# A change to a kernel

A Trainium2 kernel in raw Bass. Each change is traced through the code before it is run; then its result is given, and at the end why.

## The inputs

From the reference program:

~~~python
D_MODEL = 1024
BATCH = 1
SEQ = 1024
DEPTH = 1
DEC_BATCH = 8
DEC_SEQ = 4
PAST_LEN = 8192
PAGE_SIZE = 128
MIX_WIDTH = D_MODEL
POOL_WIDTH = MIX_WIDTH // 2
CONV_WIDTH = MIX_WIDTH - POOL_WIDTH
POOL_WINDOWS = (2, 4, 8, 16)
N_POOL_GROUPS = len(POOL_WINDOWS)
POOL_GROUP = POOL_WIDTH // N_POOL_GROUPS
POOL_STATE = max(POOL_WINDOWS) - 1
CONV_KERNEL = 31
CONV_STATE = CONV_KERNEL - 1
N_IN = POOL_WIDTH + 2 * CONV_WIDTH
PEER_HEADS = 8
PEER_KEY_DIM = 256
PEER_HALF = PEER_KEY_DIM // 2
N_KEYS = 128
N_EXPERTS = N_KEYS * N_KEYS
PEER_TOPK = 16
PEER_BLOCK = 128
N_MOD = 6
EPS = 1e-6
kernel_name = 'hybrid_pool_conformer_peer_adaln_step'
_drawn_inputs = setup_inputs
def setup_inputs(seed: int = 0) -> dict:
    key = jax.random.key(seed)
    ks = jax.random.split(key, 24)
    f32 = jnp.float32
    nrm = lambda k, shp, s: (jax.random.normal(k, shp, f32) * s).astype(f32)
    D = D_MODEL
    return {
        'x_prompt': nrm(ks[0], (BATCH, SEQ, D), 1.0),
        'x_sample': nrm(ks[1], (DEC_BATCH, DEC_SEQ, D), 1.0),
        'state_pool': nrm(ks[2], (DEPTH, DEC_BATCH, POOL_STATE, POOL_WIDTH), 1.0),
        'state_conv': nrm(ks[3], (DEPTH, DEC_BATCH, CONV_STATE, CONV_WIDTH), 0.5),
        'c_prompt': nrm(ks[4], (BATCH, D), 1.0),
        'c_sample': nrm(ks[5], (DEC_BATCH, D), 1.0),
        'w_ada': nrm(ks[6], (DEPTH, D, N_MOD * D), 0.5 * D ** -0.5),
        'b_ada': nrm(ks[7], (DEPTH, N_MOD * D), 0.02),
        'g_norm1': 1.0 + nrm(ks[8], (DEPTH, D), 0.05),
        'g_norm2': 1.0 + nrm(ks[9], (DEPTH, D), 0.05),
        'w_in': nrm(ks[10], (DEPTH, D, N_IN), D ** -0.5),
        'b_in': nrm(ks[11], (DEPTH, N_IN), 0.02),
        'w_pool': nrm(ks[12], (DEPTH, N_POOL_GROUPS, POOL_GROUP, POOL_GROUP), POOL_GROUP ** -0.5),
        'pool_scale': 1.0 + nrm(ks[13], (DEPTH, POOL_WIDTH), 0.1),
        'conv_w': nrm(ks[14], (DEPTH, CONV_KERNEL, 1, CONV_WIDTH), CONV_KERNEL ** -0.5),
        'conv_b': nrm(ks[15], (DEPTH, CONV_WIDTH), 0.02),
        'ln_g': 1.0 + nrm(ks[16], (DEPTH, CONV_WIDTH), 0.05),
        'ln_b': nrm(ks[17], (DEPTH, CONV_WIDTH), 0.02),
        'w_out': nrm(ks[18], (DEPTH, MIX_WIDTH, D), MIX_WIDTH ** -0.5),
        'b_out': nrm(ks[19], (DEPTH, D), 0.02),
        'w_query': nrm(ks[20], (DEPTH, D, PEER_HEADS * PEER_KEY_DIM), D ** -0.5),
        'sub_keys': nrm(ks[21], (DEPTH, PEER_HEADS, 2, N_KEYS, PEER_HALF), PEER_HALF ** -0.5),
        'u_table': nrm(ks[22], (DEPTH, N_EXPERTS, D), D ** -0.5),
        'v_table': nrm(ks[23], (DEPTH, N_EXPERTS, D), PEER_HEADS ** -0.5),
        'g_final': 1.0 + nrm(jax.random.fold_in(key, 99), (D,), 0.05),
    }
def setup_inputs(seed=0):
    import zlib
    import numpy as np
    out = dict(_drawn_inputs(seed))
    spreads = {}
    factors = {'g_norm2': 4.178,
     'b_in': 2.816,
     'pool_scale': 2.735,
     'conv_b': 8.0,
     'ln_g': 6.482,
     'ln_b': 21.447,
     'b_out': 6.887}
    for name, (base, spread) in spreads.items():
        noise = np.random.default_rng([zlib.crc32(name.encode()), seed]).standard_normal(out[name].shape)
        drawn = base * np.exp(spread * noise) if base else spread * noise
        out[name] = __import__('jax').numpy.asarray(drawn.astype(out[name].dtype))
    for name, factor in factors.items():
        out[name] = (out[name] * factor).astype(out[name].dtype)
    return out
~~~

## The kernel

This version passes the check below. Parts that the changes do not touch are left out, as marked.

~~~python
from contextlib import ExitStack
import concourse.bass as bass
from concourse import mybir
F32 = mybir.dt.float32
U32 = mybir.dt.uint32
ALU = mybir.AluOpType
ACT = mybir.ActivationFunctionType
AX = mybir.AxisListType.X
P = 128
D = 1024
KC = D // P
T = 1024
# ... lines 13 to 15 left out
S = NS * TS
# ... lines 17 to 30 left out
NCH = P // CH
# ... lines 32 to 34 left out
PARTS = 4
PK = H * K // PARTS
PIECES = 6
# ... lines 38 to 52 left out
def group_tiles(g):
    out = [("in", g, m, h) for m in range(3) for h in range(2)]
    out += [("out", g, n, i, h) for n in range(len(PASSES[g])) for i in range(2) for h in range(2)]
    return out + [("q", g, q, h) for q in range(PARTS) for h in range(2)]
# ... lines 57 to 74 left out
SCORES += [(part, b) for bs in GROUPS[1:] for part in range(PARTS) for b in bs]
SCORE_NO = {x: i for i, x in enumerate(SCORES)}
TOPS = [(part, b) for b in range(NB + 1) for part in range(PARTS)]
TOP_NO = {x: i for i, x in enumerate(TOPS)}
def query_steps(g):
    out = []
    for part in range(PARTS):
# ... lines 82 to 85 left out
        out.append(("s", part, bs[-1]))
# ... lines 87 to 89 left out
def top_steps(todo):
    out = []
    for i, x in enumerate(todo):
        was = todo[i - 1:i]
        out += [("top", *x, j) for j in range(first_piece(x[1]), 1)] + [("exp", *w) for w in was]
        out += [("top", *x, j) for j in range(max(1, first_piece(x[1])), 3)] + [("nrm", *w) for w in was]
        half = [(w[1], w[0] // 2) for w in was if w[0] % 2 and w != (1, SB)]
        out += [("turn", *h) for h in half] + [("top", *x, 3)] + [("turned", *h) for h in half] + [("top", *x, 4), ("top", *x, 5)]
    b = todo[-1][1]
    return out + [("gap", 1), ("exp", *todo[-1]), ("turn", b, 1), ("gap", 1), ("nrm", *todo[-1]), ("gap", 1), ("turned", b, 1)]
def mixer_steps(g):
# ... lines 101 to 110 left out
    for n, bl in enumerate(PASSES[g]):
# ... lines 112 to 114 left out
        for b in bl:
            if b != SB:
                out += [("gap", 1), ("norm", b)]
        out += [("gap", 2)] + [("turn2", b) for b in bl if b != SB]
        if SB in bl:
            out += [("gap", 3), ("norm", SB), ("gap", 2), ("turn2", SB)]
# ... lines 121 to 123 left out
def lay_out():
    slots = [[] for _ in range((NB + 1) * NCH)]
    load = [0] * len(slots)
    scored = {}
    def cost(i):
        if i[0] in COST_BLOCK:
            return COST_BLOCK[i[0]] * sum(rows(b) for b in GROUPS[i[1]]) / P
        return COST.get(i[0], 0) / (2 if i[0] == "q" and i[2] == SB else 1)
    def fill(items, at, room):
        last = at
        for i in items:
            if i[0] == "gap":
                at = max(at, last + i[1])
                continue
            if i[0] == "s":
                at = max(at, scored.get("last", 0) + 2)
            while load[at] >= (9 if at < LAG else room):
                if LAG <= at < NCH:
                    load[at + 1] += load[at] - room
                at += 1
            slots[at].append(i)
            load[at] += cost(i)
            last = at
            if i[0] == "s":
                scored["last"], scored[i[1:]] = at, at + 1
                for h in range(2):
                    slots[at + h].append(("best", *i[1:], h))
        return at
    def spread(items, s0, s1):
        n = sum(1 for i in items if i[0] == "top")
        at, last = float(s0), s0
        for i in items:
            if i[0] == "gap":
                at = max(at, last + i[1])
                continue
            if i[0] == "top" and i[3] == first_piece(i[2]) and i[1:3] in scored:
                at = max(at, scored[i[1:3]] + 1)
            last = int(at)
            if i[0] == "turn" and (last - V_LAG) % LAG > LAG - 5:
                last = at = last + LAG - (last - V_LAG) % LAG
            slots[last].append(i)
            if i[0] == "top":
                step, left = max(s1 - at, 1) / n, PIECES - 1 - i[3]
                if i[1] == 0 and left:
                    step = min(step, max(NCH * i[2] - 4 - at, 0) / left) if i[2] else step
                at += step
                n -= 1
        return last
    at = 5
    for g in range(1, NG):
        steps = mixer_steps(g) + [("gap", 1)] + query_steps(g)
# ... lines 175 to 182 stand in the diff
    return slots
def build(nc, x_prompt, x_sample, state_pool, state_conv, c_prompt, c_sample, w_ada, b_ada, g_norm1, g_norm2,
          w_in, b_in, w_pool, pool_scale, conv_w, conv_b, ln_g, ln_b, w_out, b_out, w_query, sub_keys,
          u_table, v_table, g_final, y_prompt, y_sample, pool_prompt, conv_prompt, pool_sample, conv_sample):
    x1_dram = nc.dram_tensor("x1_scratch", [NT, D], F32, kind="Internal").ap()
    h2_dram = nc.dram_tensor("h2_scratch", [NB + 1, P, D], F32, kind="Internal").ap()
    mod_dram = nc.dram_tensor("mod_scratch", [12, P, P], F32, kind="Internal").ap()
    with ExitStack() as ctx:
        def sb(name, shape, dt=F32):
            return ctx.enter_context(nc.sbuf_tensor(name, shape, dt))
        def sem(name):
            return ctx.enter_context(nc.semaphore(name))
        ps = [ctx.enter_context(nc.psum_tensor(f"bank{i}", [P, HALF], F32)) for i in range(8)]
        acc = ps[0:2]
        PAIR = ((2, 3), (4, 5))
        PROJ = (4, 5, 2, 3)
        ident = sb("ident", [P, P])
        mean_w = sb("mean_w", [P, P])
        ones1 = sb("ones1", [1, P])
        eps_c = sb("eps_c", [P, 1])
        sel = sb("sel", [P, S])
        iota = sb("iota", [P, K])
        inv = sb("inv", [P, G, 16])
        par = sb("par", [P, 36])
        bi, cb, lg, lb, psc, g1t = (par[:, a:z] for a, z in ((0, 12), (12, 16), (16, 20), (20, 24), (24, 28), (28, 36)))
        cw = sb("cw", [P, CK, G])
        modt = sb("modt", [P, 2, KC, NR])
        keyt = sb("keyt", [P, 2 * H, NKEY])
        wpn = sb("wpn", [P, G, P])
        wpw = sb("wpw", [P, G, P])
        gt1 = sb("gt1", [P, D])
        mod2 = sb("mod2", [P, 4, D])
        S2, A2, GT2 = range(3)
        gfin = mod2[:, 3]
        wring = sb("wring", [P, 2, HK, HALF])
        hbuf = sb("hbuf", [P, KC * MAXN])
        h1t = hbuf[:, :].rearrange("p (k n) -> p k n", k=KC)
        sq, rs = h1t[:, 0:G], h1t[:, G]
        bout = hbuf[0:1, KC * MAXN - D:KC * MAXN]
        mixt = sb("mixt", [P, 2 * G, MAXN])
        h2t = [hbuf[:, i * D:(i + 1) * D].rearrange("p (k t) -> p k t", k=KC) for i in range(3)]
        h2t.append(hbuf[:, 3 * D:3 * D + KC * S].rearrange("p (k t) -> p k t", k=KC))
        st_out = hbuf[0:S, 0:4 * GW].rearrange("p (s n) -> p s n", s=4)
        new_rows = hbuf[:, 4 * GW:4 * GW + 2 * G * S].rearrange("p (a g t) -> p a g t", a=2, g=G)
        BX = PS - 1
        box_a = mixt[:, 0:G, 0:BX + MAXP]
        box_b = hbuf[:, 0:3 * (BX + MAXP)].rearrange("p (g n) -> p g n", g=3)
        BS0, BS1 = 3 * (BX + MAXP), 3 * (BX + MAXP) + G * NS * (BX + TS)
        box_as = hbuf[:, BS0:BS1].rearrange("p (g b n) -> p g b n", g=G, b=NS)
        box_bs = hbuf[:, BS1:BS1 + 3 * NS * (BX + TS)].rearrange("p (g b n) -> p g b n", g=3, b=NS)
        zc = sb("zc", [P, G, CS + MAXP])
# ... lines 234 to 248 left out
        tops = sb("tops", [P, PARTS, 2, 4 * K])
# ... lines 250 to 261 left out
        gate = sb("gate", [P, RING, H, K])
# ... lines 263 to 270 left out
        s_two = dring[:, :, :].rearrange("p (i a) k -> p i a k", i=2)
        act_x = sb("act_x", [P, 2, 4, XW])
        xflat = act_x[:, :, :, :].rearrange("p a j c -> p (a j c)")
        bada = xflat[:, 0:12 * P].rearrange("p (n c) -> p n c", n=12)
        g2q = xflat[:, 12 * P:14 * P].rearrange("p (n c) -> p n c", n=2)
        more = [v_ring[:, 2 * i:2 * i + 2, :].rearrange("p a (b n) -> p (a b) n", n=HALF) for i in range(2)]
        ct = y[:, 0:KC * S].rearrange("p (k r) -> p k r", k=KC)
        modst = y[:, KC * S:KC * S + 2 * P].rearrange("p (n c) -> p n c", n=2)
        more += [r[:, a:a + 2, :].rearrange("p a (b n) -> p (a b) n", n=HALF) for r, a in ((u_ring, 0), (u_ring, 2), (u_ring, 4), (v_ring, 4))]
        more += [s_mem[:, :, :, :].rearrange("p s a m -> p s (a m)")]
        more += [m.rearrange("p a (b n) -> p (a b) n", n=HALF) for m in (h2[:, :, :], mod2[:, GT2:GT2 + 2, :])]
        places = [wring[:, 0], wring[:, 1]] + more
        krow = v_ring[:, 4:6, :].rearrange("p a (b k) -> p (a b) k", k=P)
        s0 = v_ring[:, 4:6, :].rearrange("p a (b c k) -> p (a b) c k", b=2, k=P)
        diag0 = u_ring[:, :, :].rearrange("p a (b k) -> p (a b) k", k=P)
        csil, prow, cwrow = h2[0:NR, 1, :], h2[0:36, 0, 0:P], h2[0:CK * G, 0, P:2 * P]
        sprow, scrow = xr[0:NS * PS, 1, 0:GW], xr[0:NS * CS // 2, 0, :].rearrange("p (h n) -> p h n", h=2)
        def diag_at(g, c, j):
            d = c * CK + j
            if g == 0:
                d %= DIAGS0
                return diag0[:, d] if d < 32 else dring[:, d - 32]
            return dring[:, d % 8]
        NQ = 8
        DIAGS0 = 40
        PE_CONV = 1
        def batch_no(g, c, q):
            return (g * G + c - (G - PE_CONV if g else 0)) * NQ + q
        def batch_freed(g, c, q):
            if g == 0:
                first = c * CK + q * 4
                last = min(first + 4, (c + 1) * CK) - 1
                if last < DIAGS0:
                    return 0
                return (last - DIAGS0) // CK * NQ + (last - DIAGS0) % CK // 4 + 1
            first = c * CK + q * 4
            last = min(first + 4, (c + 1) * CK) - 1
            if last < 8:
                return batch_no(g, 0, 0)
            return batch_no(g, (last - 8) // CK, (last - 8) % CK // 4) + 1
        c_in, par_in, wp_in, key_in, bada_in, g2_in, gfin_in = (
            sem(n) for n in ("c_in", "par_in", "wp_in", "key_in", "bada_in", "g2_in", "gfin_in"))
        w_at = [sem(f"w_at{i}") for i in range(len(places))]
        xr_in = [sem(f"xr_in{i}") for i in range(2)]
        bout0_in, gt1_in, mod2_in = (sem(n) for n in ("bout0_in", "gt1_in", "mod2_in"))
        bout_in, gt1s_in, mod2s_in, gt2_in, h2_in, y_in = (
            sem(n) for n in ("bout_in", "gt1s_in", "mod2s_in", "gt2_in", "h2_in", "y_in"))
        u_in = [sem(f"u_in{i}") for i in range(NU)]
        v_in = [sem(f"v_in{i}") for i in range(NV)]
        mod_stored = [sem(f"mod_stored{i}") for i in range(2)]
        mod_last = sem("mod_last")
# ... lines 322 to 327 stand in the diff
        bada_zero, x_zero = sem("bada_zero"), sem("x_zero")
        xss, xstd, xn_ready, xt_ps, xt_taken, xs_ready = (
            sem(n) for n in ("xss", "xstd", "xn_ready", "xt_ps", "xt_taken", "xs_ready"))
        proj_ps, sig_ready, glu_done, hp_ready = (sem(n) for n in ("proj_ps", "sig_ready", "glu_done", "hp_ready"))
        diag_ready, diag_used, conv_taken, box_ready, pool_ps, pool_taken, head_ready = (
            sem(n) for n in ("diag_ready", "diag_used", "conv_taken", "box_ready", "pool_ps", "pool_taken", "head_ready"))
        mean_ps, xc_ready, sq_ready, var_ps, lnstd_ready, yn_ready, cm_ready = (
            sem(n) for n in ("mean_ps", "xc_ready", "sq_ready", "var_ps", "lnstd_ready", "yn_ready", "cm_ready"))
        zs_ps, zs_ready, new_ready, st_ps, st_ready = (sem(n) for n in ("zs_ps", "zs_ready", "new_ready", "st_ps", "st_ready"))
        mix_ps, x1_ready, ss_done, std_done, h2_ready, h2_ps, h2t_ready = (
            sem(n) for n in ("mix_ps", "x1_ready", "ss_done", "std_done", "h2_ready", "h2_ps", "h2t_ready"))
        out_used, q_used, q_ps, qt_ready, s_ps, s_taken, s_used, top_ready, exp_ready, found = (
            sem(n) for n in ("out_used", "q_used", "q_ps", "qt_ready", "s_ps", "s_taken", "s_used", "top_ready", "exp_ready", "found"))
        eidt_ps, eidt_ready, fold_ready, s0_used = sem("eidt_ps"), sem("eidt_ready"), sem("fold_ready"), sem("s0_used")
        u_free, v_free, gel_ready, act_ready, act_ps, act_taken, x_ready, acc_free, fin_ss, fin_std, y_ready = (
            sem(n) for n in ("u_free", "v_free", "gel_ready", "act_ready", "act_ps", "act_taken", "x_ready", "acc_free", "fin_ss", "fin_std", "y_ready"))
        steps = lay_out()
        DVE_LAG = 1
        SPREAD_AT = (0, 1)
        turned = [sum(1 for s_ in range(V_LAG + LAG * i) for step in steps[s_] if step[0] == "turn") for i in range(2 * NB)]
        turned.append(2 * NB + 1)
        def halves(s):
            return min(max((s - V_LAG) // LAG + 1, 0), 2 * NB)
        def v_chunk(s):
            return divmod(s - V_LAG, NCH) if 0 <= s - V_LAG < NB * NCH else None
        def s_at(part, b):
            return s_two[:, SCORE_NO[part, b] % 2] if b > 1 else s_mem[:, part] if b else s0[:, part]
        TOP_MEM = {2: 4, 3: 0, 4: 1, 5: 2, 6: 3, 7: 4, SB: 0}
        def best(part, b):
            if b < 2:
                return sv[:, :, :], si[:, :, :]
            q = TOP_MEM[b]
            m = tops[:, part] if q == 4 else s_mem[:, q].rearrange("p a m -> p (a m)").rearrange("p (r v k) -> p r v k", r=PARTS, v=2)[:, part]
            return m[:, 0].rearrange("p (a k) -> p a k", a=4), m[:, 1].bitcast(U32).rearrange("p (a k) -> p a k", a=4)
        def norm_tile(b):
            return h2[:, b] if b < 2 else xr_at("x1", b)[0:rows(b)]
        def cols(b):
            i = GROUPS[GROUP_OF[b]].index(b)
            return i * P, rows(b)
        def h2_cols(b):
            return h2t[3] if b == SB else h2t[GROUPS[GROUP_OF[b]].index(b)]
        def pair(b):
            return PAIR[GROUPS[GROUP_OF[b]].index(b) % 2]
        def q_bank(b):
            return ps[2 + GROUPS[GROUP_OF[b]].index(b)]
        def prompt_cols(g):
            return P * sum(1 for b in GROUPS[g] if b < NB)
        def all_cols(g):
            return sum(rows(b) for b in GROUPS[g])
        def tile_used(i):
            t = TILES[i]
# ... lines 379 to 393 left out
        for s_, todo in enumerate(steps):
            for step in todo:
# ... lines 396 to 398 left out
                elif kind == "x":
                    transfers[s_].append(("xr", XNO["x", step[1]] + 2))
                elif kind == "in" and step[2:] == (2, 1, G - 1):
                    transfers[s_].append(("bout", step[1]))
                elif kind == "add":
                    transfers[s_ + 1].append(("x1", step[1]))
                    if step[1] == LAST:
                        transfers[s_ + 1].append(("gt1",))
                elif kind == "norm":
                    transfers[s_ + 2].append(("h2", step[1]))
                    if step[1] == LAST:
                        transfers[s_ + 2].append(("mod2",))
                elif kind == "turn2" and step[1] < LAST:
                    transfers[s_ + 1].append(("xr", XNO["x1", step[1]] + 2))
                elif kind == "state_out":
                    transfers[s_ + 1].append(("state", step[1]))
        transfers[12].append(("mod",))
# ... lines 416 to 556 left out
                    xr_load(3)
                elif i == TILE_NO["q", 0, 2, 1]:
                    x1_store(0)
                    x1_store(1)
                    xr_load(4)
                    xr_load(5)
            sp.dma_start(pool_sample[0, :, 0:PS - TS, :], state_pool[0, :, TS:PS, :]).then_inc(st_stored, 16)
            sp.dma_start(conv_sample[0, :, 0:CS - TS, :], state_conv[0, :, TS:CS, :]).then_inc(st_stored, 16)
            for s, todo in enumerate(transfers):
                for t in todo:
                    if t[0] == "xr":
                        xr_load(t[1])
                    elif t[0] == "bout":
                        bout_load(t[1])
                    elif t[0] == "x1":
                        x1_store(t[1])
                    elif t[0] == "h2":
                        h2_store(t[1])
                    elif t[0] == "state":
                        state_store(t[1])
                    elif t[0] == "gt1":
                        sample_gt1()
                    elif t[0] == "mod2":
                        sample_mod2()
                    elif t[0] == "mod":
                        last_modulations()
                p = s // NCH
                if s % NCH == NCH - 2 and 0 < p < NB:
                    h2_load(p + 1)
                if s % NCH == V_LAG + 3 and 0 < p < NB:
                    y_store(p - 1)
                    y_load(p)
            y_store(LAST)
            sp.wait_ge(x1_stored[SB % 2], 16 * (SB // 2 + 1))
            for j in range(TS):
                sp.dma_start(y[j * S:j * S + NS, :], x1_dram[T:NT, :].rearrange("(r j) d -> j r d", j=TS)[j]).then_inc(y_in, 16)
                sp.dma_start(mod2[j * S:j * S + NS, GT2].rearrange("p (n j c) -> p n j c", n=2, j=4),
                             mod_dram[10:12].rearrange("n (j q) c -> q n j c", q=S)[1:NR]).then_inc(gt2_in, 16)
            sp.wait_ge(y_ready, NB + 1)
            for j in range(TS):
                sp.dma_start(y_sample[:, j, :], y[j * S:j * S + NS, :]).then_inc(y_stored, 16)
            sp.wait_ge(y_stored, NB * 16 + TS * 16)
            sp.wait_ge(st_stored, 16 * (4 + 2 * NS))
        @block.gpsimd
        def _(pool):
            pool.memset(bada[:, :, :], 0.0)
            pool.memset(g2q[:, :, :], 0.0)
            pool.drain().then_inc(bada_zero, 1)
            pool.memset(ident[:, :], 0.0)
            pool.drain()
# ... lines 607 to 614 stand in the diff
            pool.memset(sel[:, :], 0.0)
            pool.memset(act_w[:, :], 0.0)
            for g, w in enumerate(WIN):
                for t in range(16):
                    pool.memset(inv[:, g, t:t + 1], w / min(t + 1, w))
            for k in range(K):
                pool.memset(iota[:, k:k + 1], float(k))
            for q in range(4):
                pool.drain()
                pool.affine_select(out=sel[:, :], in_=sel[:, :], compare_op=ALU.not_equal, fill=1.0, base=-q * S,
                                   pattern=[[-1, S]], channel_multiplier=1)
            pool.drain().then_inc(const_ready, 1)
            def first_boxes():
                pool.wait_ge(hp_ready, G)
                a, b, z, n = box_a, box_b, zp, BX + prompt_cols(0)
                pool.tensor_tensor(a[:, :, 0:n], z[:, :, 1:n + 1], z[:, :, 0:n], ALU.add)
                pool.drain()
                pool.tensor_tensor(b[:, :, 2:n], a[:, 1:4, 2:n], a[:, 1:4, 0:n - 2], ALU.add)
                pool.drain()
                pool.tensor_tensor(a[:, 2:4, 6:n], b[:, 1:3, 6:n], b[:, 1:3, 2:n - 4], ALU.add)
                pool.drain()
                pool.tensor_tensor(b[:, 2:3, 14:n], a[:, 3:4, 14:n], a[:, 3:4, 6:n - 8], ALU.add)
                pool.drain()
                for w, k in ((box_a, 0), (box_b, 1)):
                    m = w[:, 0:3:2, BX:BX + 16]
                    last = pool.tensor_tensor(m, m, inv[:, k:k + 3:2, :], ALU.mult)
                last.then_inc(box_ready, 1)
            pool.wait_ge(proj_ps, projected_at(0, 2, G - 1))
            pool.dma_start(bout, b_out).then_inc(bout0_in, 16)
            first_boxes()
            for n in range(4, 10):
                pool.wait_ge(mod_taken, n + 1)
                pool.dma_start(mod_dram[n], modst[:, n % 2]).then_inc(mod_stored[n % 2], 16)
                if n % 2:
                    for i in range(2):
                        pool.wait_ge(mod_stored[i], 16 * (n // 2 - 1))
                    out, ready = {5: (gt1[:, :], gt1_in), 7: (mod2[:, S2], mod2_in), 9: (mod2[:, A2], mod2_in)}[n]
                    mod_row(pool, out, n // 2, 0, P, ready)
            def u_fetch(b, k):
                n = b * P + k
                if k % PK == 0:
                    if b < NB:
                        pool.wait_ge(found, TOP_NO[k // PK, b] + 1)
                    else:
                        pool.wait_ge(fold_ready, 1)
                if n >= NU:
                    pool.wait_ge(u_free, n - NU + 1)
                col = eid[:, b % RING, k:k + 1] if b < NB else eids[:, k:k + 1]
                pool.indirect_dma_start(u_ring[:, n % NU], None, u_table[0], bass.IndirectOffsetOnAxis(ap=col, axis=0)
                                        ).then_inc(u_in[n % NU], 16)
# ... lines 665 to 700 left out
        def _(act):
            act.wait_ge(c_in, 32)
            act.activation(csil, csil, ACT.Silu).then_inc(csil_ready, 1)
            def diagonals(g, c, q):
                if g == NG - 1 and c == 0 and q == 0:
                    act.wait_ge(s_used, PARTS * len(GROUPS[1]))
# ... lines 707 to 784 left out
            def take_scores(part, b):
                act.wait_ge(s_ps, SCORE_NO[part, b] + 1)
                if SCORE_NO[part, b] >= 2 * PARTS + 2:
                    act.wait_ge(s_used, SCORE_NO[part, b] - 2 * PARTS - 1)
# ... lines 789 to 807 left out
            def spread(b, i):
                act.wait_ge(act_taken, 2 * b + i // 2 + 1)
                if b == 0 and i == 0:
                    act.wait_ge(x_zero, 1)
                n = b * P + S * i
                if n >= 2 * S:
                    act.wait_ge(v_free, n - S)
                spots = act_x[:, i % 2, :, XB:XB + 8 * S].rearrange("p j (r c) -> p j r c", c=S)
                if b < NB:
                    src = actt[:, :].rearrange("p (j a q) -> p j a q", j=4, a=2)[:, :, :, 8 * (i % 2):8 * (i % 2) + 8]
                    act.activation(spots[0:HK2, :, :, 0], src[0:HK2, :, 0], ACT.Copy)
                    act.activation(spots[HK2:P, :, :, 16], src[HK2:P, :, 1], ACT.Copy).then_inc(x_ready, 1)
                else:
                    act.activation(spots[HK2:P, :, :, 16], spots[HK2:P, :, :, 17], ACT.Copy)
                    act.activation(spots[:, :, :, 0], actt[:, 0:S].rearrange("p (r j) -> p j r", j=TS), ACT.Copy).then_inc(x_ready, 1)
# ... lines 823 to 872 left out
            for part, b in SCORES[:2 * PARTS]:
# ... lines 874 to 878 left out
            for p in range(NB + 1):
                for c in range(NCH):
                    if v_chunk(p * NCH + c):
# ... lines 882 to 885 left out
                        if i in SPREAD_AT:
                            spread(b, 2 * h + SPREAD_AT.index(i))
                    if p == NB and c == NSG + 2:
                        take_weights(NB, 0)
                        spread(NB, 0)
# ... lines 891 to 896 left out
                    for step in steps[p * NCH + c]:
# ... lines 898 to 926 left out
                        elif kind == "norm":
# ... lines 928 to 938 left out
                        elif kind == "exp":
# ... lines 940 to 944 left out
        def _(dve):
# ... lines 946 to 1002 left out
            def boxes(g):
                dve.wait_ge(hp_ready, g * G + G)
                todo = [(box_a, box_b, zp, BX + prompt_cols(g))]
                if SB in GROUPS[g]:
                    todo.append((box_as, box_bs, zps, BX + TS))
# ... lines 1008 to 1060 left out
            def norm(b):
                n = rows(b)
                x, h = xr_at("x1", b)[0:n], norm_tile(b)
                if b < NB:
                    dve.wait_ge(mod2_in, 16 * 2)
                else:
                    dve.wait_ge(mod2s_in, 16 * NS * 2)
                if b >= 2:
                    dve.wait_ge(x1_stored[b % 2], 16 * (b // 2 + 1))
                dve.wait_ge(std_done, b + 1)
                r = nst[0:n, b % 2, 2:3]
                dve.reciprocal(r, nst[0:n, b % 2, 1:2])
                dve.drain()
                dve.scalar_tensor_tensor(out=h, in0=x, scalar=r, in1=mod2[0:n, A2], op0=ALU.mult, op1=ALU.mult)
                dve.drain()
                dve.tensor_tensor(h, h, mod2[0:n, S2], ALU.add).then_inc(h2_ready, 1)
                dve.drain()
# ... lines 1078 to 1111 left out
            def piece(part, b, i):
# ... lines 1113 to 1120 left out
                elif i == 2:
                    if b < 2:
                        key_top(part, b, 3)
                    if (part, b) == (PARTS - 1, 0):
# ... lines 1125 to 1181 left out
            def weigh(b, h):
                if b < NB:
                    dve.wait_ge(gel_ready, PARTS * b + 2 * h + 2)
# ... lines 1185 to 1189 left out
                else:
                    dve.wait_ge(gel_ready, PARTS * NB + 1)
# ... lines 1192 to 1194 left out
                    for q in range(4):
                        part, where = slice(q * S, (q + 1) * S), slice(q * PK, (q + 1) * PK)
                        dve.tensor_tensor(act_w[part, where], dot[part, b % 2, 0:PK],
                                          gate[part, b % RING, 2 * q:2 * q + 2, :].rearrange("p h k -> p (h k)"), ALU.mult)
                dve.drain().then_inc(act_ready, 1)
            def finish(b):
                dve.wait_ge(v_free, P * (b + 1) if b < NB else P * NB + S)
                dve.wait_ge(gfin_in, 16)
                dve.wait_ge(gt2_in, 16 if b < NB else 16 * (1 + TS))
                for i in range(2):
                    dve.tensor_tensor(scratch[:, i * HALF:(i + 1) * HALF], acc[i][:, :], mod2[:, GT2, i * HALF:(i + 1) * HALF], ALU.mult)
                dve.drain().then_inc(acc_free, 1)
                dve.wait_ge(y_in, 16 * (b + 1 if b < NB else NB + TS))
                dve.tensor_tensor(y[:, :], y[:, :], scratch[:, :], ALU.add)
                dve.drain()
                dve.tensor_tensor_reduce(scratch[:, :], y[:, :], y[:, :], 1.0, 0.0, ALU.mult, ALU.add, st[:, 2:3]).then_inc(fin_ss, 1)
                dve.wait_ge(fin_std, b + 1)
                dve.reciprocal(st[:, 5:6], st[:, 3:4])
                dve.drain()
                dve.scalar_tensor_tensor(out=y[:, :], in0=y[:, :], scalar=st[:, 5:6], in1=gfin, op0=ALU.mult, op1=ALU.mult).then_inc(y_ready, 1)
                dve.drain()
            dve.wait_ge(ct_ps, 1)
            dve.tensor_copy(ct[:, :, 0:NR], ps[7][:, 0:KC * NR].rearrange("p (k r) -> p k r", k=KC)).then_inc(ct_ready, 1)
            dve.wait_ge(bada_in, 16 * 4)
            modulation(0)
            norm_x(0)
            modulation(1)
            dve.wait_ge(par_ps, 1)
            dve.tensor_copy(par[:, :], ps[6][:, 0:36])
            dve.tensor_copy(cw[:, :, :], ps[6][:, P:P + CK * G].rearrange("p (j c) -> p j c", c=G))
            dve.drain().then_inc(par_ready, 1)
            norm_x(1)
            modulation(2)
            modulation(3)
            dve.wait_ge(modt_ps, 4)
            m = ps[6][:, :].rearrange("p (n j q) -> p (n j) q", n=4, q=S)
            dve.tensor_copy(modt[:, 0], m[:, 0:KC, 0:NR])
            dve.scalar_tensor_tensor(out=modt[:, 1], in0=m[:, KC:2 * KC, 0:NR], scalar=1.0, in1=g1t.unsqueeze(2).broadcast_to([P, KC, NR]),
                                     op0=ALU.add, op1=ALU.mult).then_inc(modt_ready, 1)
            for c in range(G):
                glu(0, c)
            dve.drain()
            taps(PE_CONV, G)
            dve.wait_ge(g2_in, 16 * 4)
            for n in (8, 9):
                modulation(n)
            centre(0)
            scale(0)
            add_x(0)
            norm(0)
# ... lines 1245 to 1255 stand in the diff
                        if kind == "state":
                            states()
                        elif kind == "xn":
                            g = GROUP_OF[step[1]]
                            if step[1] == GROUPS[g][0]:
                                halo(g)
                            norm_x(step[1])
                        elif kind == "x" and step[1] == SB:
                            sample_columns()
                        elif kind == "in" and step[2:4] == (1, 1):
                            glu(step[1], step[4])
                        elif kind == "box":
                            boxes(step[1])
                        elif kind == "centre":
                            centre(step[1])
                        elif kind == "var":
                            scale(step[1])
                        elif kind == "add":
                            add_x(step[1])
                        elif kind == "norm":
                            norm(step[1])
                        elif kind == "best":
                            key_tops(*step[1:])
                        elif kind == "top":
                            piece(*step[1:])
                        elif kind == "nrm":
                            normalise(*step[1:])
                        elif kind == "turned":
                            transposed_numbers(*step[1:])
                        elif kind == "state_out" and step[1] == 0:
                            new_states()
                    if p == 0 and c in (8, 9):
                        modulation(2 + c)
                    if p and c == 0:
                        weigh(p - 1, 1)
                    if p < NB and c == LAG:
                        weigh(p, 0)
                    if p and c == V_LAG:
                        finish(p - 1)
                    if p == NB and c == NSG:
                        weigh(NB, 0)
                    if p == LAST and c == NCH - 1:
                        for q in range(4):
                            dve.tensor_copy(eids[q * S:(q + 1) * S, :], eid[q * S:(q + 1) * S, SB % RING, q * PK:(q + 1) * PK])
                        dve.drain().then_inc(fold_ready, 1)
            finish(NB)
        @block.tensor
        def _(pe):
            def tile(*t):
                i = TILE_NO[t]
                pe.wait_ge(w_at[PLACE[i]], 16 * (NTH[i] + 1))
                return places[PLACE[i]]
            def modulation(n):
# ... lines 1309 to 1311 left out
                for h in range(2):
                    w = tile("ada", n, h)
                    for k in range(HK):
                        for j in range(4):
                            last = pe.matmul(bank[j * S:(j + 1) * S, 0:P], ct[:, h * HK + k, :], w[:, k, j * P:(j + 1) * P],
# ... lines 1317 to 1477 left out
            def states_turned():
                xr_wait(pe, "state", 0)
                xr_wait(pe, "state", 1)
                for c in range(G):
                    n = NS * PS
                    pe.transpose(ps[2][:, c * n:(c + 1) * n], sprow[:, c * P:(c + 1) * P], ident[0:n, 0:n])
                    for h in range(2):
                        last = pe.transpose(ps[3 + h][:, c * n:(c + 1) * n], scrow[:, h, c * P:(c + 1) * P], ident[0:n, 0:n])
                last.then_inc(zs_ps, 1)
            def states_out(s):
                g = NG - 1
                if s == 0:
                    pe.wait_ge(new_ready, 1)
                if s >= 2:
                    pe.wait_ge(st_ready, s - 1)
                t = prompt_cols(g)
                for c in range(G):
                    src = (zp[:, c, t:t + PS], zc[:, c, t:t + CS], new_rows[:, 0, c], new_rows[:, 1, c])[s]
                    n = (PS, CS, S, S)[s]
                    last = pe.transpose(ps[2 + s % 2][0:n, c * P:(c + 1) * P], src, ident[:, :])
                last.then_inc(st_ps, 1)
            def weights(b, h):
                i = 2 * b + h
                pe.wait_ge(act_ready, i + 1)
                pe.wait_ge(eidt_ready, turned[i])
                if i:
                    pe.wait_ge(act_taken, i)
                if b < NB:
                    for a in range(2):
                        last = pe.matmul(ps[6][a * HK2:(a + 1) * HK2, P:2 * P], act_w[:, h * HK2:(h + 1) * HK2], ident[:, :], start=True, stop=True)
                    last.then_inc(act_ps, 1)
                else:
                    pe.matmul(ps[6][:, P:P + S], act_w[:, :], sel[:, :], start=True, stop=True).then_inc(act_ps, 1)
            def tokens(b, c):
                i, r = c // 8, c % 8
                if r == 0:
                    pe.wait_ge(x_ready, 4 * b + i + 1)
                if c == 0 and b:
                    pe.wait_ge(acc_free, b)
                n_rows = NCH if b < NB else NSG
                a = XB + 31 * r - 8 * (i % 2)
                for j0 in (0, 2):
                    for j in (j0, j0 + 1):
                        n = b * P + 4 * c + j
                        _, landed, times = v_place(n)
                        pe.wait_ge(landed, 16 * (times + 1))
                    for h in range(2):
                        for j in (j0, j0 + 1):
                            n = b * P + 4 * c + j
                            last = pe.matmul(acc[h][j * S:(j + 1) * S, :], act_x[:, i % 2, j, a:a + S],
# ... lines 1528 to 1534 stand in the diff
            last.then_inc(ct_ps, 1)
            pe.wait_ge(ct_ready, 1)
            modulation(0)
            pe.wait_ge(par_in, 16 * 7)
            pe.transpose(ps[6][:, 0:36], prow, ident[0:36, 0:36])
            pe.transpose(ps[6][:, P:P + CK * G], cwrow, ident[0:CK * G, 0:CK * G]).then_inc(par_ps, 1)
            modulation(1)
            modulation(2)
# ... lines 1543 to 1548 stand in the diff
            modulation_turned(2)
            modulation_turned(3)
            for m in range(3):
                for h in range(2):
                    for c in range(G):
                        project(0, m, h, c)
            modulation(4)
            modulation(5)
            for c in range(PE_CONV):
                convolve(0, c, 0, NQ)
            keys_turned(0)
            keys_turned(1)
            for n in range(6, 10):
                modulation(n)
            keys_turned(2)
            keys_turned(3)
            for c in range(G):
                pool_out(0, c)
            mean(0)
            variance(0)
            for b, i in ((0, 0), (0, 1), (1, 0)):
                for h in range(2):
                    mix(b, 0, i, h)
            for part, b in SCORES[:2 * PARTS]:
                if part == 0:
                    h2_turned(b)
                for h in range(2):
                    query(part, b, h)
                scores(part, b)
                if (part, b) == (0, 0):
                    for h in range(2):
                        mix(1, 0, 1, h)
            modulation(10)
            modulation(11)
            for p in range(NB + 1):
                for c in range(NCH):
                    if v_chunk(p * NCH + c):
                        b, vc = v_chunk(p * NCH + c)
                        if vc % LAG == 0:
                            weights(b, vc // LAG)
                        tokens(b, vc)
                    if p == NB and c == NSG + 2:
                        weights(NB, 0)
                    for step in steps[p * NCH + c]:
                        kind = step[0]
                        if kind == "state":
                            states_turned()
                        elif kind == "x":
                            x_turned(step[1])
                        elif kind == "in":
                            project(*step[1:])
# ... lines 1600 to 1625 left out
def kernel(**inputs):
# ... lines 1627 to 1632 left out
    for name in _INS:
        a = _np.ascontiguousarray(inputs[name])
        arrays[f"in_{name}_dram"] = a
        args.append(nc.dram_tensor(f"in_{name}_dram", a.shape, _mybir.dt.from_np(a.dtype), kind="ExternalInput").ap())
    for i, shape in enumerate(_OUTS):
        args.append(nc.dram_tensor(f"out_{i}_dram", shape, _mybir.dt.float32, kind="ExternalOutput").ap())
# ... lines 1639 to 1641 left out
~~~

## The check

Each version is built for the chip and then run in the instruction-level simulator with its race detector on. The run must end, and the outputs must be finite and agree with the reference within bounds. A version can fail by a data race, a semaphore race, a deadlock, NaN or inf, wrong values, a read of memory that it has not written, or a refusal by the build. The simulator fills memory that was never written with NaN and refuses most reads of bytes that still belong to an earlier tile.

## Change 1, to the kernel above

~~~diff
--- before.py
+++ after.py
@@ -175,8 +175,11 @@
         if SB in GROUPS[g]:
             steps += [("state_out", s) for s in range(4)]
         at = fill(steps, at, ROOM[g])
-    spread(top_steps([(part, 0) for part in range(1, PARTS)]), 0, 18)
-    slots[5] += [("exp", 0, 0), ("nrm", 0, 0)]
+    for i in range(PIECES):
+        slots[3 * i // 4].append(("top", 1, 0, i))
+    slots[5].append(("exp", 0, 0))
+    slots[7].append(("nrm", 0, 0))
+    spread(top_steps([(part, 0) for part in range(1, PARTS)])[PIECES:], 4.5, 20)
     last = 0
     for b in range(1, NB + 1):
         last = spread(top_steps([(part, b) for part in range(PARTS)]), max(last, 24 + 30 * (b - 1)), min(24 + 30 * b, NB * NCH - 3))
@@ -322,6 +325,7 @@
         x1_stored = [sem(f"x1_stored{i}") for i in range(2)]
         h2_stored = [sem(f"h2_stored{i}") for i in range(2)]
         st_stored, y_stored = sem("st_stored"), sem("y_stored")
+        ident_ready = sem("ident_ready")
         const_ready, csil_ready, ct_ps, ct_ready, par_ps, par_ready, key_ps, key_ready, wp_ready = (
             sem(n) for n in ("const_ready", "csil_ready", "ct_ps", "ct_ready", "par_ps", "par_ready", "key_ps", "key_ready", "wp_ready"))
         mod_ps, mod_taken, modt_ps, modt_ready = (sem(n) for n in ("mod_ps", "mod_taken", "modt_ps", "modt_ready"))
@@ -607,8 +611,9 @@
             pool.affine_select(out=ident[:, :], in_=ident[:, :], compare_op=ALU.not_equal, fill=1.0, base=0,
                                pattern=[[-1, P]], channel_multiplier=1)
             pool.memset(eps_c[:, :], EPS)
+            pool.memset(ct[:, :, :], 0.0)
+            pool.drain().then_inc(ident_ready, 1)
             pool.memset(ones1[:, :], 1.0)
-            pool.memset(ct[:, :, :], 0.0)
             pool.memset(mean_w[:, :], 1.0 / GW)
             pool.memset(zp[:, :, 0:PS], 0.0)
             pool.memset(zc[:, :, 0:CS], 0.0)
@@ -1245,11 +1250,12 @@
             for i in range(PIECES):
                 piece(0, 0, i)
             add_x(1)
-            norm(1)
             for p in range(NB + 1):
                 for c in range(NCH):
                     if p < NB or c < NSG:
                         chunk(p, c)
+                    if p == 0 and c == 0:
+                        norm(1)
                     slot = p * NCH + c - DVE_LAG
                     for step in steps[slot] if slot >= 0 else []:
                         kind = step[0]
@@ -1528,7 +1534,7 @@
                                              v_place(n)[0][:, h * HALF:(h + 1) * HALF], start=(c == 0), stop=(c == n_rows - 1))
                             if h:
                                 last.then_inc(v_free, 1)
-            pe.wait_ge(const_ready, 1)
+            pe.wait_ge(ident_ready, 1)
             pe.wait_ge(csil_ready, 1)
             for k in range(KC):
                 last = pe.transpose(ps[7][:, k * NR:(k + 1) * NR], csil[:, k * P:(k + 1) * P], ident[0:NR, 0:NR])
@@ -1543,6 +1549,7 @@
             pe.wait_ge(par_ready, 1)
             modulation_turned(0)
             modulation_turned(1)
+            pe.wait_ge(const_ready, 1)
             for b in GROUPS[0]:
                 x_turned(b)
             modulation(3)
~~~

### Trace

1. The diff, hunk by hunk.
   - `lay_out`: pieces of `("top", 1, 0, i)` get fixed slots. `exp(0,0)` stays in slot 5 and `nrm(0,0)` goes to slot 7. The rest of block 0 is spread from 4.5 to 20 after `[PIECES:]`.
   - A new semaphore `ident_ready`.
   - Pool: the `ct` memset moves up, then a drain increments `ident_ready`; `ones1` falls after it.
   - DVE: `norm(1)` moves behind `chunk(0, 0)`. It touches `h2[:, 1]`, `nst`, `std_done`, `h2_ready`.
   - PE: the first wait becomes `ident_ready`.
   - PE: `const_ready` is awaited just before the first `x_turned`.

2. Does `[PIECES:]` cut exactly the six pieces of part 1? The todo is (1,0), (2,0), (3,0). For the first, `was` is empty, so `top_steps` emits only tops. `range(first_piece, 1)`, `range(max(1, ..), 3)`, 3, 4, 5 make six if `first_piece(0)` is 0. That function's body is left out, but the prologue runs `for i in range(PIECES): piece(0, 0, i)` for the same block. The cut therefore ends at `("top", 2, 0, 0)`.

3. Slots of part 1: `3 * i // 4` gives 0, 0, 1, 2, 3, 3, so the order of pieces holds. Each runs one chunk later because of `DVE_LAG = 1`, at c = 1, 1, 2, 3, 4, 4.

4. Does the float start 4.5 reach a list index? `last = s0` is 4.5, but the first item is a top, so `last = int(at)` gives 4 before any use as an index. There are 12 tops and the step is 15.5/12 = 1.29. The part-0 clamp does not apply, since `i[1]` is 2 or 3. Part 2 lands in slots 4, 5, 7, 8, 9, 10; part 3 in 12, 13, 14, 16, 17, 18. `exp(1,0)` is at 5, `nrm(1,0)` and `turn(0,0)` at 8 and `turned(0,0)` at 9, before any shift of the turn by its `LAG` rule. The tail sits at about 20, 21, 22.

5. Is the order by `TOP_NO` kept? Tops run (0,0), (1,0) to slot 3, (2,0) from 4, (3,0) from 12. `exp(0,0)` is appended to slot 5 before the spread appends `exp(1,0)`, so counts on `exp_ready` advance in part order. `nrm(0,0)` in slot 7 precedes `nrm(1,0)` in 8. Block 1 starts at `max(last, 24)` with last = 0, after the last top of block 0 in slot 18.

6. Deadlines. With `PK = H * K // PARTS` and four parts per block, rows of part 1 are wanted a quarter block in, part 2 at half, part 3 at three quarters. If the block is 32 chunks of 4, these are chunks 8, 16 and 24; the last pieces run at c = 4, 11 and 19. The earlier schedule, one top per slot over 18 slots, put the last piece at 17, so part 3 slips by one. `weigh(0, 0)` at c == LAG needs the gates of parts 0 and 1, normalised at c = 8 and 9. `weigh(0, 1)` runs at p = 1, after the tail.

7. `s0` shares bytes with `v_ring[:, 4:6]`, and `(PARTS - 1, 0)` at piece 2 is the special case tied to it. That piece was in slot 14 and is in slot 14 now (14.83). The release of `s0` does not slip.

8. `turned[i]` is computed from the new `steps`, so waits on `eidt_ready` follow the shifted turns. The turn shift `last + LAG - (last - V_LAG) % LAG` can move the later turn only to a window start, and following gaps use that `last`.

9. Does pulling `exp(1,0)` ahead of `nrm(0,0)` overwrite anything? Formerly `nrm(0,0)` came in slot 5 and `exp(1,0)` in slot 7. Now Act may do both exps before the DVE normalises part 0. If the exps kept a sum or maximum in one buffer for all parts, this would be a race. `gate` is `[P, RING, H, K]`, with separate heads for each part. The bodies of `exp` and `normalise` are left out; no printed line shows a shared statistic.

10. `ident_ready`. The affine select on `ident`, the `eps_c` memset and the `ct` memset all precede `pool.drain().then_inc(ident_ready, 1)`. The Trainium skill's PSUM page says an increment on a drain waits for the engine to go idle, so the increment covers them. The DVE's `tensor_copy(ct[:, :, 0:NR], ..)` follows `ct_ps`, which follows `ident_ready`, so the zero fill cannot land on the copied values.

11. What runs on PE between the two waits? The transposes of `csil`, `prow` and `cwrow` use `ident`; `modulation(0..2)` uses `ct` and weight tiles; `modulation_turned` has its body left out, but its natural operand is `ident`. `norm_x(0)` on the DVE leads Act to a square root with `eps_c`, which is inside the early drain. `ones1`, `mean_w`, `sel`, `inv`, `iota`, `zp` and `zc` stay behind `const_ready`. The first `project` follows `x_turned`, so `proj_ps` still implies `const_ready` for writes beside the zero fill in `zp` and `zc`.

12. Can `const_ready` block? Pool's memsets up to it wait on nothing printed, so the second PE wait is met. It is a level wait on 1 and nothing clears it.

13. `norm(1)` after `chunk(0, 0)`: slot is -1 at c = 0, so no step comes between, and the norm precedes piece (1,0,0). `add_x(1)` is now followed directly by a chunk. `mixer_steps` puts `("gap", 1), ("norm", b)` after the add, and the loop runs a chunk in between, so that neighbourhood already occurs for later blocks. `norm` has `wait_ge(std_done, b + 1)`, and `std_done` 2 comes from the sum in `add_x(1)`.

14. Can `chunk(0, 0)` wait on something that needs `norm(1)`? The chunk needs gathered rows; `u_fetch` waits for `found` >= 1 at k = 0, given by piece (0,0) earlier on the DVE. PE meanwhile stops in `h2_turned(1)` until `h2_ready` is 2. A cycle appears only if the first gathers wait for `u_ring` places still holding query weights used for block 1. `u_ring` does appear among the weight places (`(u_ring, 0)`, `(u_ring, 2)`, `(u_ring, 4)`). The placement table is left out, but the printed `u_fetch` waits only for `found` and, for n >= NU, `u_free`, so the first gathers wait for no such place.

15. The other gather prerequisites are met first. Pool's loop to n = 9 needs `mod_taken` 10, and DVE does `modulation(8)` and `(9)` before `centre(0)`. `bout0_in` and `first_boxes` depend on group 0 projections only.

16. Hazards on `h2[:, 1]`: `csil` lived there at the start and was consumed before `ct_ps`. A later write leaves more room for earlier users. Block 1 chunks read it at p = 1.

17. Weighing. No printed line shows a fault. The riskiest change is `norm(1)` behind `chunk(0, 0)`. The next risk is the order of `exp(1,0)` and `nrm(0,0)`. The riskiest new access that does close is PE's early read of `ident` and `ct`, closed by `pool.drain().then_inc(ident_ready, 1)`. The forecast is a pass, with deadlock as the chief alternative.

Verdict before the run: it passes the check (chance of passing: 66 in 100).

### Result

The version passed the check.

## Why change 1 passed

A near version failed with a data race:

~~~text
RaceCondition: Single-core race (core 0)
READ(gate) without proper synchronization with prior op WRITE(gate) which is Activation instruction #104, but this READ is only synchronized with Activation instructions through #103.
Prior Instruction I-9185 : ACT Activation wait:S[top_ready]>=1 out=[dt.float32@gate_set:[[384, 128], [1, 32]]] in=[dt.float32@gate_set:[[384, 128], [1, 32]], 0, 1, 0] func=ActivationFunctionType.Exp  update:S[exp_ready]++1
Current Instruction I-10794 : DVE TensorReduce wait:S[exp_ready]>=1 out=[dt.float32@fsum_set:[[2, 128], [1, 2]]] in=[dt.float32@gate_set:[[384, 128], [16, 2], [1, 16]]] op=AluOpType.add axis=AxisListType.X 
~~~

From that version to this one:

~~~diff
--- before.py
+++ after.py
@@ -178,6 +178,7 @@
     for i in range(PIECES):
         slots[3 * i // 4].append(("top", 1, 0, i))
+    slots[5].append(("exp", 0, 0))
+    slots[7].append(("nrm", 0, 0))
     spread(top_steps([(part, 0) for part in range(1, PARTS)])[PIECES:], 4.5, 20)
-    slots[5] += [("exp", 0, 0), ("nrm", 0, 0)]
     last = 0
     for b in range(1, NB + 1):
@@ -325,4 +326,5 @@
         h2_stored = [sem(f"h2_stored{i}") for i in range(2)]
         st_stored, y_stored = sem("st_stored"), sem("y_stored")
+        ident_ready = sem("ident_ready")
         const_ready, csil_ready, ct_ps, ct_ready, par_ps, par_ready, key_ps, key_ready, wp_ready = (
             sem(n) for n in ("const_ready", "csil_ready", "ct_ps", "ct_ready", "par_ps", "par_ready", "key_ps", "key_ready", "wp_ready"))
@@ -610,6 +612,7 @@
                                pattern=[[-1, P]], channel_multiplier=1)
             pool.memset(eps_c[:, :], EPS)
+            pool.memset(ct[:, :, :], 0.0)
+            pool.drain().then_inc(ident_ready, 1)
             pool.memset(ones1[:, :], 1.0)
-            pool.memset(ct[:, :, :], 0.0)
             pool.memset(mean_w[:, :], 1.0 / GW)
             pool.memset(zp[:, :, 0:PS], 0.0)
@@ -1532,5 +1535,5 @@
                             if h:
                                 last.then_inc(v_free, 1)
-            pe.wait_ge(const_ready, 1)
+            pe.wait_ge(ident_ready, 1)
             pe.wait_ge(csil_ready, 1)
             for k in range(KC):
@@ -1547,4 +1550,5 @@
             modulation_turned(0)
             modulation_turned(1)
+            pe.wait_ge(const_ready, 1)
             for b in GROUPS[0]:
                 x_turned(b)
~~~

The fragile place is the order of two entries in slot 5. In the new `spread(..., 4.5, 20)` the twelve tops step by 15.5/12, about 1.29. `("top", 2, 0, 0)` lands in slot 4, and `("exp", 1, 0)`, the next item, at int(5.79) = 5, the slot that also holds `("exp", 0, 0)`. Act runs a slot in list order. The counts of `exp_ready` carry no part number, so part 0's exp must increment first. `slots[5].append(("exp", 0, 0))` standing before the `spread` call keeps that order.

The near version ran `slots[5] += [("exp", 0, 0), ("nrm", 0, 0)]` after the call, so exp(1,0) stood first. Its message fits: the DVE reduce with `exp_ready`>=1 reads `gate`, while the Activation with `top_ready`>=1, which is part 0's exp, is #104 and only #103 is covered. That #103 is exp(1,0) is likely. The old kernel had the late append too, but its spread from 0 to 18 stepped by one and put exp(1,0) in slot 7.

The deciding rule comes from the code and the message: a count wait is met by whichever increment comes first. The separate move of `nrm` to slot 7 was not run alone.

On a chip. No chip run of this version is shown, and a pass in the simulator leaves that open.

The trace in hindsight. Step 5 decided it: `exp(0,0)` is appended before the spread appends `exp(1,0)`, so the counts advance in part order. The recount of slots and chunks in steps 3 to 7 agrees. 

Steps 2, 9, 11, 13 and 14 rest partly on left-out bodies: `first_piece`, `exp` and `normalise`, `modulation_turned`, `add_x`, and the placement table. The pass settles, in the simulator, step 14's open hang and step 9's doubt about shared buffers. Step 17 ranked `norm(1)` above the exp order and described the latter as exp(1,0) against nrm(0,0); the near failure was exp(1,0) ahead of exp(0,0).

To carry over. When a schedule is respread and a hand-placed step shares a slot with spread ones, work out which entry is appended first, because a shared count semaphore identifies steps only by their order.
